# A change to a kernel

A Trainium2 kernel in Tile. Each change is traced through the code before it is run; then its result is given, and at the end why.

## The inputs

From the reference program:

~~~python
D_MODEL = 2048
BATCH = 1
SEQ = 512
DEPTH = 1
CHUNK = 64
Q_BLOCK = 128
HEAD_DIM = 64
D_MIX = D_MODEL
N_GROUPS = 4
GROUP_W = D_MIX // N_GROUPS
SB_HEADS = GROUP_W // HEAD_DIM
SB_WINDOW = 1024
DIFF_HEADS = GROUP_W // (2 * HEAD_DIM)
DIFF_WINDOW = 1024
LRU_BLOCKS = 8
LRU_BW = GROUP_W // LRU_BLOCKS
LRU_C = 8.0
LRU_CONV = 4
SC_CONV = 3
D_FF = 2 * D_MODEL
FFN_CONV = 3
N_BUCKETS = 32
MAX_DISTANCE = 128
N_IN_BLOCKS = 11
IN_COLS = N_IN_BLOCKS * GROUP_W
NORM_EPS = 1e-6
NEG_INF = -1e30
kernel_name = "hybrid_parallel_group_stream_encoder"
_drawn_inputs = setup_inputs
def setup_inputs(seed: int = 0) -> dict:
    key = jax.random.key(seed)
    ks = jax.random.split(key, 17)
    f32 = jnp.float32
    nrm = lambda k, s: jax.random.normal(k, s, dtype=f32)
    u = jax.random.uniform(ks[11], (DEPTH, GROUP_W), dtype=f32, minval=0.9, maxval=0.999)
    a0 = u ** (1.0 / LRU_C)
    return {
        "x": nrm(ks[0], (BATCH, SEQ, D_MODEL)),
        "norm_gains": 1.0 + 0.01 * nrm(ks[1], (DEPTH, 4, D_MODEL)),
        "w_in": nrm(ks[2], (DEPTH, D_MODEL, IN_COLS)) * D_MODEL ** -0.5,
        "w_out": nrm(ks[3], (DEPTH, D_MIX, D_MODEL)) * D_MIX ** -0.5,
        "rel_bias": 0.5 * nrm(ks[4], (N_BUCKETS, DIFF_HEADS)),
        "diff_lambda": 0.1 * nrm(ks[5], (DEPTH, 4, HEAD_DIM)),
        "diff_subln_g": 1.0 + 0.01 * nrm(ks[6], (DEPTH, 2 * HEAD_DIM)),
        "lru_conv_w": nrm(ks[7], (DEPTH, LRU_CONV, GROUP_W)) * LRU_CONV ** -0.5,
        "lru_conv_b": 0.01 * nrm(ks[8], (DEPTH, GROUP_W)),
        "lru_w_gate": nrm(ks[9], (DEPTH, 2, LRU_BLOCKS, LRU_BW, LRU_BW)) * LRU_BW ** -0.5,
        "lru_b_gate": 0.01 * nrm(ks[10], (DEPTH, 2, GROUP_W)),
        "lru_lambda": jnp.log(a0) - jnp.log1p(-a0),
        "sc_conv_w": nrm(ks[12], (DEPTH, SC_CONV, GROUP_W)) * SC_CONV ** -0.5,
        "ffn_w_up": nrm(ks[13], (DEPTH, D_MODEL, 2 * D_FF)) * D_MODEL ** -0.5,
        "ffn_conv_w": nrm(ks[14], (DEPTH, FFN_CONV, 2 * D_FF)) * FFN_CONV ** -0.5,
        "ffn_w_down": nrm(ks[15], (DEPTH, D_FF, D_MODEL)) * D_FF ** -0.5,
    }
def setup_inputs(seed=0):
    import zlib
    import numpy as np
    out = dict(_drawn_inputs(seed))
    spreads = {}
    factors = {'norm_gains': 3.023,
     'diff_subln_g': 64.0,
     'lru_conv_b': 15.893,
     'lru_b_gate': 64.0,
     'diff_lambda': 2.903}
    for name, (base, spread) in spreads.items():
        noise = np.random.default_rng([zlib.crc32(name.encode()), seed]).standard_normal(out[name].shape)
        drawn = base * np.exp(spread * noise) if base else spread * noise
        out[name] = __import__('jax').numpy.asarray(drawn.astype(out[name].dtype))
    for name, factor in factors.items():
        out[name] = (out[name] * factor).astype(out[name].dtype)
    return out
~~~

## The kernel

This version passes the check below. Parts that the changes do not touch are left out, as marked.

~~~python
from contextlib import ExitStack
import numpy as np
import concourse.bass as bass
import concourse.tile as tile
from concourse import mybir
from concourse._compat import with_exitstack
F32 = mybir.dt.float32
F32R = mybir.dt.float32r
AF = mybir.ActivationFunctionType
ALU = mybir.AluOpType
PSUM = bass.MemoryType.PSUM
DRAM = bass.MemoryType.DRAM
P = 128
S = 512
D = 2048
KT = D // P
FF = 2 * D
EPS = 1e-6
ALL = slice(0, S)
HALVES = (slice(0, S // 2), slice(S // 2, S))
NEG = -1e30
LAM_INIT = 0.8 - 0.6
PC = {}
_n = 0
for _name, _w in (("g", 64), ("lru_w", 16), ("lru_b", 4), ("b_gate", 8), ("lam", 4), ("sc_w", 12),
                  ("ffn_w", 192), ("sub_g", 1), ("dl", 256), ("rel", 4)):
    PC[_name] = _n
    _n += _w
NPAR = _n
CI, CT, C1, CJ, CH = 0, 128, 256, 384, 512
NCON = CH + 640
KB = {0: (0, 512), 1: (512, 384), 3: (896, 128), 2: (1024, 256)}
BANKS = ((0, 512, (0,)), (512, 512, (1, 3)), (1024, 256, (2,)))
@with_exitstack
# ... lines 35 to 40 stand in the diff
    big = ctx.enter_context(tc.tile_pool(name="big", bufs=16))
    dram = ctx.enter_context(tc.tile_pool(name="dram", bufs=1, space=DRAM))
    mm = ctx.enter_context(tc.tile_pool(name="mm", bufs=4, space=PSUM))
    pa = ctx.enter_context(tc.tile_pool(name="pa", bufs=4, space=PSUM))
    def mm_tile():
        return mm.tile([P, S], F32, name="mm")
# ... lines 47 to 53 stand in the diff
    ident = con[:, CI:CI + P]
    ones = con[:, C1:C1 + P]
    flip = con[:, CJ:CJ + P]
    def pc(name, i=0):
# ... lines 58 to 107 stand in the diff
            V.tensor_tensor(out=lo, in0=src, in1=hi.bitcast(F32), op=ALU.subtract)
        else:
            A.activation(out=hi, in_=src, func=AF.Copy, scale=scale)
            V.scalar_tensor_tensor(out=lo, in0=src, scalar=scale, in1=hi.bitcast(F32),
                                   op0=ALU.mult, op1=ALU.subtract)
    def rstd_of(ss, n, dst, tmp):
        w = dst.shape[-1]
        v = tmp()[:, 0:w]
        V.tensor_scalar(out=v, in0=ss, scalar1=1.0 / n, scalar2=EPS, op0=ALU.mult, op1=ALU.add)
        y = tmp()[:, 0:w]
        A.activation(out=y, in_=ss, func=AF.Ln, scale=1.0 / n, bias=eps)
        A.activation(out=y, in_=y, func=AF.Exp, scale=-0.5)
        V.tensor_tensor(out=v, in0=v, in1=y, op=ALU.mult)
        V.tensor_tensor(out=v, in0=v, in1=y, op=ALU.mult)
        V.tensor_scalar(out=v, in0=v, scalar1=-0.5, scalar2=1.5, op0=ALU.mult, op1=ALU.add)
        V.tensor_tensor(out=dst, in0=v, in1=y, op=ALU.mult)
    held_back = []
# ... lines 125 to 131 stand in the diff
                tc.add_manual_dep(ins.ins, i.name, mybir.DependencyInfo(
                    mybir.DependencyClass.NoSync, mybir.DependencyReason.DATA), reason="table sets")
        return ins
    act_h = [act.tile([P, S], F32R, name=f"ah{k}") for k in range(KT)]
    act_l = [act.tile([P, S], F32R, name=f"al{k}") for k in range(KT)]
    natural = list(range(KT))
    y_d = [dram.tile([P, S], F32, name=f"y_d{k}") for k in range(KT)]
    x1_d = [dram.tile([P, 4, S], F32, name=f"x1_d{q}") for q in range(4)]
    f_d = dram.tile([4, 640], F32, name="f_d")
    with ExitStack() as ph:
        t2p = ph.enter_context(tc.tile_pool(name="t2p", bufs=8))
        t5p = ph.enter_context(tc.tile_pool(name="t5p", bufs=6))
        ph1 = ph.enter_context(tc.tile_pool(name="ph1", bufs=1))
        sm = ph.enter_context(tc.tile_pool(name="sm", bufs=4))
        def t2(dt=F32):
            return t2p.tile([P, S], dt, name="t2")
        def t515():
            return t2p.tile([P, 515], F32, name="t515", bufs=2)
        def t5(dt=F32):
            return t5p.tile([P, 1280], dt, name="t5")
        def big_tile(dt=F32):
            return big.tile([P, S], dt, name="big")
        ssum = ph1.tile([P, S], F32, name="ssum")
# ... lines 155 to 163 stand in the diff
                    A.activation(out=sq, in_=xr[:, kk], func=AF.Square)
                    if c + kk == 0:
                        G.tensor_copy(out=ssum, in_=sq)
                    else:
                        G.tensor_tensor(out=ssum, in0=ssum, in1=sq, op=ALU.add)
        wg = ph1.tile([P, 8, P], F32, name="wg")
        tri_r = const.tile([P, P], F32R, name="tri_r")
        ones_r = const.tile([P, P], F32R, name="ones_r")
        rstd0 = ph1.tile([P, S], F32, name="rstd0")
        rstd0q = ph1.tile([P, S], F32, name="rstd0q")
        rcol = ph1.tile([P, 4], F32, name="rcol")
        def load_consts():
            nc.sync.dma_start(out=par[:, 64:NPAR], in_=params[:, 64:NPAR])
            nc.sync.dma_start(out=con, in_=consts[:, 0:CH])
            nc.sync.dma_start(out=wg, in_=wgate)
# ... lines 179 to 204 stand in the diff
            nc.sync.dma_start(out=y_d[k], in_=y)
        def lru_group(pair, before=None):
            xs, gs = {}, {}
            def evac(u, ps):
                b = 2 * pair + u // 2
                if u % 2 == 0:
                    xs[b] = t515()
                    V.memset(xs[b][:, 0:3], 0.0)
                    mul_rstd(xs[b][:, 3:515], ps)
                else:
                    gs[b] = big_tile()
                    mul_rstd(gs[b], ps)
            in_group(pair, evac, before=before)
            return xs, gs
        lru0 = lru_group(0, first)
        negb = ph1.tile([P, 8], F32, name="negb")
        V.tensor_scalar(out=negb, in0=par[:, PC["b_gate"]:PC["b_gate"] + 8], scalar1=-1.0, scalar2=0.0,
                        op0=ALU.mult, op1=ALU.add)
# ... lines 223 to 229 left out
        V.scalar_tensor_tensor(out=la_e, in0=lam_ap, scalar=-1.0, in1=lam_ap, op0=ALU.mult, op1=ALU.max)
        A.activation(out=la_e, in_=la_e, func=AF.Exp, scale=-1.0)
        V.tensor_scalar(out=la_s, in0=la_e, scalar1=2.0, scalar2=0.0, op0=ALU.add, op1=ALU.add)
        V.reciprocal(out=la_s, in_=la_s)
        V.tensor_tensor(out=la_s, in0=la_s, in1=la_e, op=ALU.mult)
        V.tensor_tensor(out=la_q, in0=la_s, in1=la_s, op=ALU.mult)
# ... lines 236 to 239 left out
        V.tensor_tensor(out=la_m, in0=la_m, in1=la_s, op=ALU.mult)
        V.tensor_scalar(out=la_e, in0=lam_ap, scalar1=-1.0, scalar2=0.0, op0=ALU.mult, op1=ALU.max)
        V.scalar_tensor_tensor(out=sp8, in0=la_m, scalar=2.0, in1=la_e, op0=ALU.mult, op1=ALU.add)
        V.tensor_scalar(out=sp8, in0=sp8, scalar1=8.0, scalar2=0.0, op0=ALU.mult, op1=ALU.add)
        V.tensor_scalar(out=nsp8, in0=sp8, scalar1=-1.0, scalar2=0.0, op0=ALU.mult, op1=ALU.add)
# ... lines 245 to 247 left out
        for i in range(2):
            V.tensor_tensor(out=lmp[:, i * 64:(i + 1) * 64], in0=par[:, dl + 128 * i:dl + 128 * i + 64],
                            in1=par[:, dl + 128 * i + 64:dl + 128 * i + 128], op=ALU.mult)
            V.reduce_sum(out=lm[:, i:i + 1], in_=lmp[:, i * 64:(i + 1) * 64], axis=mybir.AxisListType.X)
        A.activation(out=lm, in_=lm, func=AF.Exp)
        lam = ph1.tile([P, 1], F32, name="lam")
        V.scalar_tensor_tensor(out=lam, in0=lm[:, 0:1], scalar=LAM_INIT, in1=lm[:, 1:2],
                               op0=ALU.add, op1=ALU.subtract)
# ... lines 256 to 276 stand in the diff
                    T.matmul(ps, lhsT=wg[:, gi * 4 + b, :], rhs=xc, start=True, stop=True)
                    e = big_tile()
                    order_act(A.activation(out=e, in_=ps, func=AF.Exp, scale=-1.0,
                                           bias=negb[:, gi * 4 + b:gi * 4 + b + 1]))
                    V.tensor_scalar(out=e, in0=e, scalar1=1.0, scalar2=0.0, op0=ALU.add, op1=ALU.add)
                    V.reciprocal(out=e, in_=e)
                    sig.append(e)
                a = big_tile()
                A.activation(out=a, in_=sig[0], func=AF.Exp, scale=nsp8[:, b:b + 1])
                th = sig[0]
                A.activation(out=th, in_=sig[0], func=AF.Tanh, scale=sp8[:, b:b + 1])
                V.tensor_tensor(out=xc, in0=xc, in1=sig[1], op=ALU.mult)
                a2 = sig[1]
# ... lines 290 to 305 stand in the diff
                mul_rstd(t, ps, rstd0q if u % 2 == 0 else rstd0)
                dst.setdefault(u // 2, []).append(t)
            in_group(g, evac)
        def v_group(g, dst):
            def evac(u, ps):
# ... lines 311 to 386 stand in the diff
                    rows = slice(64 * m, 64 * m + 64)
                    lg = pa_tile()
                    T.matmul(lg[:, 0:w], lhsT=q[rows, i * P:(i + 1) * P], rhs=k[rows, 0:w], start=True, stop=True)
                    pt = t2()
                    mx = sm.tile([P, 4], F32, name="mx")
                    V.tensor_tensor_reduce(out=pt[:, 0:w], in0=lg[:, 0:w], in1=TT[h][:, 512 - w:512], scale=1.0,
# ... lines 393 to 399 stand in the diff
                V.tensor_tensor(out=rs[1][:, 3:4], in0=rs[1][:, 3:4], in1=lam, op=ALU.mult)
                V.tensor_scalar(out=p[1][:, 0:w], in0=p[1][:, 0:w], scalar1=rs[1][:, 3:4], scalar2=0.0,
# ... lines 402 to 457 stand in the diff
            t = t2()
            V.tensor_scalar(out=t, in0=cb[:, 1:513], scalar1=pc("sc_w", 3 * b), scalar2=0.0,
                            op0=ALU.mult, op1=ALU.add)
            for j in (1, 2):
# ... lines 462 to 468 stand in the diff
                if kind == "c":
                    t = t515()
                    V.memset(t[:, 0:3], 0.0)
                    mul_rstd(t[:, 3:515], ps)
                else:
                    t = big_tile()
                    mul_rstd(t, ps)
                sc[(kind, b)] = t
            in_group(8 + gi, evac, Y_ORDER if gi == 2 else natural)
            done = [b for b in range(4) if all((kd, b) in sc for kd in "cxb")]
            for b in done:
# ... lines 480 to 485 stand in the diff
        ph2 = ph.enter_context(tc.tile_pool(name="ph2", bufs=1))
        def t2(dt=F32):
# ... lines 488 to 498 stand in the diff
                self.acc = ph2.tile([P, S // 2], F32, name="ss", bufs=4)
            def add(self, src):
                sq = t1()
                A.activation(out=sq, in_=src, func=AF.Square)
                if self.n == 0:
                    self.first = sq
# ... lines 505 to 525 stand in the diff
                m = mg[k][:, ts]
                V.tensor_tensor(out=m, in0=m, in1=rstd1[:, ts], op=ALU.mult)
                V.tensor_tensor(out=x1, in0=x1, in1=m, op=ALU.add)
# ... lines 529 to 551 stand in the diff
            ub, conv = {}, {}
            def evac(half, u, ps, ts):
                if ts.start == 0:
                    ub[half, u] = ffp.tile([P, 514], F32, name="ub", bufs=5)
                    V.memset(ub[half, u][:, 0:2], 0.0)
                t = ub[half, u]
                V.tensor_tensor(out=t[:, 2 + ts.start:2 + ts.stop], in0=ps, in1=rstd2[:, ts], op=ALU.mult)
                if ts.stop < S:
                    return
                ch = 3 * (half * 32 + 4 * j + u)
                y = t2()
                V.tensor_scalar(out=y, in0=t[:, 0:512], scalar1=pc("ffn_w", ch), scalar2=0.0,
                                op0=ALU.mult, op1=ALU.add)
                for i in (1, 2):
                    V.scalar_tensor_tensor(out=y, in0=t[:, i:i + 512], scalar=pc("ffn_w", ch + i), in1=y,
                                           op0=ALU.mult, op1=ALU.add)
                if half == 0:
                    A.activation(out=y, in_=y, func=AF.Gelu_apprx_tanh)
                    conv[u] = y
                else:
                    V.tensor_tensor(out=y, in0=y, in1=conv[u], op=ALU.mult)
                    split(y, gh[:, u], gl[:, u])
# ... lines 574 to 581 left out
        acc = [None] * KT
        ss3 = [SumSq(), SumSq()]
        def down_group(j, g, ts, hf=None):
            def evac(u, ps):
                k = 4 * g + u
                if j == 0:
                    acc[k] = big.tile([P, S], F32, name="big")
# ... lines 589 to 602 stand in the diff
                                       op0=ALU.mult, op1=ALU.mult)
                (G if k % 8 < 5 else V).tensor_tensor(out=t, in0=t, in1=x1s[k][:, ts], op=ALU.add)
                nc.sync.dma_start(out=out[hf, k], in_=t)
        up(0)
        for j in range(NJ - 1):
            up(j + 1)
            for g in range(4):
                down_group(j, g, ALL)
        x1s = [act.tile([P, S], F32, name=f"ah{k}") for k in range(KT)]
        for k in range(KT):
            nc.sync.dma_start(out=x1s[k], in_=x1_d[k // 4][:, k % 4])
# ... lines 614 to 620 stand in the diff
    (("x", 1), ("b", 1), ("c", 2), ("x", 2)),
    (("b", 2), ("c", 3), ("x", 3), ("b", 3)),
)
def _buckets():
# ... lines 625 to 627 left out
    rel = np.arange(-511, 129)
    out = np.zeros(rel.shape, np.int64)
    for first, b in starts:
# ... lines 631 to 647 left out
def _layout(x, norm_gains, w_in, w_out, rel_bias, diff_lambda, diff_subln_g, lru_conv_w, lru_conv_b,
            lru_w_gate, lru_b_gate, lru_lambda, sc_conv_w, ffn_w_up, ffn_conv_w, ffn_w_down):
    cols = lambda a: np.asarray(a).reshape(-1, P).T
    par = np.zeros((P, NPAR), np.float32)
# ... lines 652 to 655 left out
    put("lru_w", taps(lru_conv_w[0]))
# ... lines 657 to 663 left out
    put("rel", rel_bias)
    wg = np.zeros((P, 8, P), np.float32)
    for g in range(2):
        for n in range(8):
            r = 64 * (n % 2)
            wg[r:r + 64, g * 4 + n // 2, r:r + 64] = lru_w_gate[0, g, n]
# ... lines 670 to 677 stand in the diff
    win[10] = win[10][y_pairs]
    nat = lambda n: [tuple(range(4 * i, 4 * i + 4)) for i in range(n)]
    dn = _chunks(ffn_w_down[0], nat(4))
    return {
        "xT": np.ascontiguousarray(x[0].T).reshape(KT, P, S),
        "params": par,
        "consts": _constants(),
# ... lines 685 to 690 left out
def kernel(**inputs):
# ... lines 692 to 696 left out
    for name, a in named.items():
        arrays[f"in_{name}_dram"] = a
        args.append(nc.dram_tensor(f"in_{name}_dram", a.shape, mybir.dt.from_np(a.dtype), kind="ExternalInput").ap())
    args.append(nc.dram_tensor("out_0_dram", (2, KT, P, S // 2), F32, kind="ExternalOutput").ap())
# ... lines 701 to 705 left out
~~~

## The check

Each version is built for the chip and then run in the instruction-level simulator with its race detector on. The run must end, and the outputs must be finite and agree with the reference within bounds. A version can fail by a data race, a semaphore race, a deadlock, NaN or inf, wrong values, a read of memory that it has not written, or a refusal by the build. The simulator fills memory that was never written with NaN and refuses most reads of bytes that still belong to an earlier tile. Tile gives a tile its slot at its first write; tiles of one tag take their slots in the order in which the code first writes them, while other ready work may be reordered; a deadlock over slots is found when the kernel is built.

## Change 1, to the kernel above

~~~diff
--- before.py
+++ after.py
@@ -35,6 +35,7 @@
 def trunk(ctx: ExitStack, tc: tile.TileContext, xT, params, consts, wgate, w_in, w_out, w_up, w_dn, out):
     nc = tc.nc
     V, A, G, T = nc.vector, nc.scalar, nc.gpsimd, nc.tensor
+    ctx.enter_context(tc.manual_schedule(engines={mybir.EngineType.PE}))
     const = ctx.enter_context(tc.tile_pool(name="const", bufs=1))
     act = ctx.enter_context(tc.tile_pool(name="act", bufs=1))
     wp = ctx.enter_context(tc.tile_pool(name="wp", bufs=3))
@@ -47,7 +48,8 @@
     def pa_tile():
         return pa.tile([P, S], F32, name="pa")
     par = const.tile([P, NPAR], F32, name="par")
-    nc.sync.dma_start(out=par[:, 0:64], in_=params[:, 0:64])
+    with tc.high_priority():
+        nc.sync.dma_start(out=par[:, 0:64], in_=params[:, 0:64])
     con = const.tile([P, CH], F32, name="con")
     eps = const.tile([P, 1], F32, name="eps")
     V.memset(eps, EPS)
@@ -58,50 +60,56 @@
         return par[:, PC[name] + i:PC[name] + i + 1]
     def gain(i, k):
         return pc("g", i * KT + k)
-    def chunk(src):
+    def chunk(src, pieces=1):
         with tc.high_priority():
             raw = wp.tile([P, 2, S], F32, name="w_raw")
-            nc.sync.dma_start(out=raw, in_=src)
             hi = wp.tile([P, 2, S], F32R, name="w_hi")
             lo = wp.tile([P, 2, S], F32R, name="w_lo")
-            A.copy(out=hi, in_=raw)
-            V.tensor_tensor(out=lo, in0=raw, in1=hi.bitcast(F32), op=ALU.subtract)
+            for i in range(pieces):
+                sl = slice(2 * i // pieces, 2 * (i + 1) // pieces)
+                nc.sync.dma_start(out=raw[:, sl], in_=src[:, sl])
+                A.copy(out=hi[:, sl], in_=raw[:, sl])
+                V.tensor_tensor(out=lo[:, sl], in0=raw[:, sl], in1=hi[:, sl].bitcast(F32), op=ALU.subtract)
         return hi, lo
+    beside = {}
+    clock = [0]
+    def at(block, fn):
+        assert block >= clock[0], (block, clock[0])
+        beside.setdefault(block, []).append(fn)
+    def tick():
+        clock[0] += 1
+        for fn in beside.pop(clock[0], ()):
+            fn()
+    def flush():
+        while beside:
+            tick()
     def matmul3(ps, sh, sl, mh, ml, first, last):
         T.matmul(ps, lhsT=sh, rhs=mh, start=first, stop=False)
         T.matmul(ps, lhsT=sh, rhs=ml, start=False, stop=False)
         T.matmul(ps, lhsT=sl, rhs=mh, start=False, stop=last)
-    def group(chunks, hi, lo, order, evac, pool_tile=mm_tile, ts=ALL, before=None):
+    def group(chunks, hi, lo, order, evac, pool_tile=mm_tile, ts=ALL, before=None, tokens_out=False):
         n = len(chunks)
         w = ts.stop - ts.start
         pss = [pool_tile()[:, 0:w] for _ in range(4)]
         for c in range(n):
             if before is not None:
                 before(c)
-            wh, wl = chunk(chunks[c])
-            for u in range(4):
+            fine = before is not None and c == 0
+            wh, wl = chunk(chunks[c], 2 if fine else 1)
+            for u, kk in ([(u, kk) for kk in range(2) for u in range(4)] if fine else
+                          [(u, kk) for u in range(4) for kk in range(2)]):
                 us = slice(u * P, (u + 1) * P)
-                for kk in range(2):
-                    k = order[2 * c + kk]
-                    matmul3(pss[u], wh[:, kk, us], wl[:, kk, us], hi[k][:, ts], lo[k][:, ts],
-                            c == 0 and kk == 0, c == n - 1 and kk == 1)
-                if c == n - 1:
+                k = order[2 * c + kk]
+                first, last = c == 0 and kk == 0, c == n - 1 and kk == 1
+                if tokens_out:
+                    matmul3(pss[u], hi[k][:, us], lo[k][:, us], wh[:, kk], wl[:, kk], first, last)
+                else:
+                    matmul3(pss[u], wh[:, kk, us], wl[:, kk, us], hi[k][:, ts], lo[k][:, ts], first, last)
+                if last:
                     with tc.high_priority():
                         evac(u, pss[u])
-    def group_n(chunks, hi, lo, order, evac):
-        n = len(chunks)
-        pss = [mm_tile() for _ in range(4)]
-        for c in range(n):
-            wh, wl = chunk(chunks[c])
-            for u in range(4):
-                us = slice(u * P, (u + 1) * P)
-                for kk in range(2):
-                    k = order[2 * c + kk]
-                    matmul3(pss[u], hi[k][:, us], lo[k][:, us], wh[:, kk], wl[:, kk],
-                            c == 0 and kk == 0, c == n - 1 and kk == 1)
-                if c == n - 1:
-                    with tc.high_priority():
-                        evac(u, pss[u])
+                if kk == 1:
+                    tick()
     def split(src, hi, lo, scale=None):
         if scale is None:
             A.copy(out=hi, in_=src)
@@ -125,7 +133,7 @@
     def traced():
         return len(nc.cur_bb.bb.instructions)
     def after_act(mark):
-        held_back[:] = [i for i in list(nc.cur_bb.bb.instructions)[mark:] if i.engine == mybir.EngineType.Activation]
+        held_back[:] = [i for i in list(nc.cur_bb.bb.instructions)[mark:] if type(i).__name__ == "InstActivation"]
     def order_act(ins):
         for i in held_back:
             if i.name != ins.ins.name:
@@ -155,9 +163,12 @@
         def load_x(c):
             with tc.high_priority():
                 xr = t5()[:, 0:2 * S].rearrange("p (k t) -> p k t", k=2)
-                nc.sync.dma_start(out=xr, in_=xT[2 * c:2 * c + 2].rearrange("k p t -> p k t"))
+                if c > 0:
+                    nc.sync.dma_start(out=xr, in_=xT[2 * c:2 * c + 2].rearrange("k p t -> p k t"))
                 for kk in range(2):
                     k = 2 * c + kk
+                    if c == 0:
+                        nc.sync.dma_start(out=xr[:, kk], in_=xT[k])
                     split(xr[:, kk], act_h[k], act_l[k], gain(0, k))
                 for kk in range(2):
                     sq = t2()
@@ -179,26 +190,25 @@
             A.copy(out=tri_r, in_=con[:, CT:CT + P])
             A.copy(out=ones_r, in_=ones)
         def norm0():
+            ps = pa_tile()
+            T.matmul(ps, lhsT=ones, rhs=ssum, start=True, stop=True)
             with tc.high_priority():
-                ps = pa_tile()
-                T.matmul(ps, lhsT=ones, rhs=ssum, start=True, stop=True)
                 rstd_of(ps, D, rstd0, t2)
-                V.tensor_scalar(out=rstd0q, in0=rstd0, scalar1=0.125, scalar2=0.0, op0=ALU.mult, op1=ALU.add)
-                ps = pa_tile()
-                for tb in range(4):
-                    T.matmul(ps[:, tb:tb + 1], lhsT=rstd0[:, tb * P:(tb + 1) * P], rhs=ident[:, 0:1],
-                             start=True, stop=True)
-                V.tensor_copy(out=rcol, in_=ps[:, 0:4])
+            V.tensor_scalar(out=rstd0q, in0=rstd0, scalar1=0.125, scalar2=0.0, op0=ALU.mult, op1=ALU.add)
+        def norm0_columns():
+            ps = pa_tile()
+            for tb in range(4):
+                T.matmul(ps[:, tb:tb + 1], lhsT=rstd0[:, tb * P:(tb + 1) * P], rhs=ident[:, 0:1],
+                         start=True, stop=True)
+            V.tensor_copy(out=rcol, in_=ps[:, 0:4])
         def first(c):
             load_x(c)
             if c == 2:
                 load_consts()
-            if c == 7:
-                norm0()
+        at(31, norm0)
+        at(50, norm0_columns)
         def in_group(g, evac, order=natural, **kw):
             group([w_in[g, c] for c in range(8)], act_h, act_l, order, evac, **kw)
-        def in_group_n(g, evac):
-            group_n([w_in[g, c] for c in range(8)], act_h, act_l, natural, evac)
         def mul_rstd(dst, ps, r=None):
             V.tensor_tensor(out=dst, in0=ps, in1=rstd0 if r is None else r, op=ALU.mult)
         def store_y(k, y):
@@ -256,21 +266,26 @@
         gsub = ph1.tile([P, 1], F32, name="gsub")
         V.tensor_scalar(out=gsub, in0=pc("sub_g"), scalar1=1.0 - LAM_INIT, scalar2=0.0,
                         op0=ALU.mult, op1=ALU.add)
-        for pair in range(2):
-            xs, gs = lru0 if pair == 0 else lru_group(1)
+        def lru(pair, xs, gs):
+            t0 = clock[0]
             mark = traced()
-            for b in (2 * pair, 2 * pair + 1):
-                A.activation(out=gs[b], in_=gs[b], func=AF.Gelu_apprx_tanh)
-            after_act(mark)
             keep = {}
-            for b in (2 * pair, 2 * pair + 1):
-                xb = xs[b]
-                xc = t2()
-                V.tensor_scalar(out=xc, in0=xb[:, 0:512], scalar1=pc("lru_w", 4 * b), scalar2=pc("lru_b", b),
-                                op0=ALU.mult, op1=ALU.add)
-                for j in range(1, 4):
-                    V.scalar_tensor_tensor(out=xc, in0=xb[:, j:j + 512], scalar=pc("lru_w", 4 * b + j), in1=xc,
-                                           op0=ALU.mult, op1=ALU.add)
+            blocks = (2 * pair, 2 * pair + 1)
+            def conv():
+                for b in blocks:
+                    order_act(A.activation(out=gs[b], in_=gs[b], func=AF.Gelu_apprx_tanh))
+                after_act(mark)
+                for b in blocks:
+                    xb = xs[b]
+                    xc = t2()
+                    V.tensor_scalar(out=xc, in0=xb[:, 0:512], scalar1=pc("lru_w", 4 * b), scalar2=pc("lru_b", b),
+                                    op0=ALU.mult, op1=ALU.add)
+                    for j in range(1, 4):
+                        V.scalar_tensor_tensor(out=xc, in0=xb[:, j:j + 512], scalar=pc("lru_w", 4 * b + j), in1=xc,
+                                               op0=ALU.mult, op1=ALU.add)
+                    keep[b] = xc
+            def gates(b):
+                xc = keep[b]
                 sig = []
                 for gi in range(2):
                     ps = pa_tile()
@@ -290,16 +305,35 @@
                 V.tensor_tensor(out=a2, in0=a, in1=a, op=ALU.mult)
                 V.scalar_tensor_tensor(out=a2, in0=a2, scalar=1.0, in1=th, op0=ALU.add, op1=ALU.mult)
                 keep[b] = (a, a2, xc)
-            after_act(mark)
-            for b in (2 * pair, 2 * pair + 1):
-                a, a2, xc = keep[b]
-                order_act(A.activation(out=a2, in_=a2, func=AF.Sqrt))
-                V.tensor_tensor(out=xc, in0=xc, in1=a2, op=ALU.mult)
-                V.tensor_tensor_scan(out=a, data0=a, data1=xc, initial=0.0, op0=ALU.mult, op1=ALU.add)
-                y = t2()
-                V.tensor_tensor(out=y, in0=a, in1=gs[b], op=ALU.mult)
-                store_y(8 + b, y)
-            after_act(mark)
+            def scan():
+                after_act(mark)
+                for b in blocks:
+                    a, a2, xc = keep[b]
+                    order_act(A.activation(out=a2, in_=a2, func=AF.Sqrt))
+                    V.tensor_tensor(out=xc, in0=xc, in1=a2, op=ALU.mult)
+                    V.tensor_tensor_scan(out=a, data0=a, data1=xc, initial=0.0, op0=ALU.mult, op1=ALU.add)
+                    y = t2()
+                    V.tensor_tensor(out=y, in0=a, in1=gs[b], op=ALU.mult)
+                    store_y(8 + b, y)
+                after_act(mark)
+            at(t0 + 1, conv)
+            at(t0 + 6, lambda: gates(blocks[0]))
+            at(t0 + 10, lambda: gates(blocks[1]))
+            at(t0 + 16, scan)
+        lru(0, *lru0)
+        lru(1, *lru_group(1))
+        TT = [ph1.tile([P, S], F32, name=f"TT{h}") for h in range(4)]
+        def bias_values():
+            onehot = t5()[0:32, 0:640]
+            nc.sync.dma_start(out=onehot, in_=consts[0:32, CH:CH + 640])
+            fb = t5()[0:4, 0:640]
+            for c0, cw in ((0, 512), (512, 128)):
+                ps = pa_tile()
+                T.matmul(ps[0:4, 0:cw], lhsT=par[0:32, PC["rel"]:PC["rel"] + 4], rhs=onehot[:, c0:c0 + cw],
+                         start=True, stop=True)
+                V.tensor_copy(out=fb[:, c0:c0 + cw], in_=ps[0:4, 0:cw])
+            nc.sync.dma_start(out=f_d, in_=fb)
+        at(clock[0] + 26, bias_values)
         def qk_group(g, dst):
             def evac(u, ps):
                 t = big_tile()
@@ -311,76 +345,103 @@
                 t = big_tile()
                 A.activation(out=t, in_=ps, func=AF.Copy, scale=rcol[:, u:u + 1])
                 dst.append(t)
-            in_group_n(g, evac)
-        def stick(pr, q, k, vs):
-            o = pa_tile()
-            for e in range(2):
-                rows = slice(64 * e, 64 * e + 64)
-                h = 2 * pr + e
-                na, sp, ls = t5(), t5(), t5()
-                pz = []
-                for c0, cw, kbs in BANKS:
-                    z = pa_tile()
-                    for kb in kbs:
-                        off, w = KB[kb]
-                        T.matmul(z[:, off - c0:off - c0 + w], lhsT=k[rows, kb * P:(kb + 1) * P],
-                                 rhs=q[rows, kb * P:512], start=kb == kbs[0], stop=kb == kbs[-1])
-                    cs = slice(c0, c0 + cw)
+            in_group(g, evac, tokens_out=True)
+        def stick(t0, pr, e, q, k, vs):
+            rows = slice(64 * e, 64 * e + 64)
+            h = 2 * pr + e
+            st = {}
+            def mask(t, kb):
+                off = KB[kb][0]
+                G.affine_select(out=t[:, off:off + P], in_=t[:, off:off + P], pattern=[[1, P]],
+                                compare_op=ALU.is_gt, fill=0.0, base=0, channel_multiplier=-1)
+            def logits(bank):
+                c0, cw, kbs = BANKS[bank]
+                if not st:
+                    for n in ("na", "sp", "ls"):
+                        st[n] = t5()
+                    st["sh"], st["sl"] = t5(F32R), t5(F32R)
+                na, sp, ls, sh, sl = (st[n] for n in ("na", "sp", "ls", "sh", "sl"))
+                z = pa_tile()
+                for kb in kbs:
+                    off, w = KB[kb]
+                    T.matmul(z[:, off - c0:off - c0 + w], lhsT=k[rows, kb * P:(kb + 1) * P],
+                             rhs=q[rows, kb * P:512], start=kb == kbs[0], stop=kb == kbs[-1])
+                cs = slice(c0, c0 + cw)
+                with tc.issue_after(pre[0].ins):
                     A.activation(out=na[:, cs], in_=z[:, 0:cw], func=AF.Abs)
                     A.activation(out=na[:, cs], in_=na[:, cs], func=AF.Exp, scale=-1.0)
                     A.activation(out=na[:, cs], in_=na[:, cs], func=AF.Ln, bias=1.0)
-                    V.scalar_tensor_tensor(out=sp[:, cs], in0=z[:, 0:cw], scalar=0.0, in1=na[:, cs],
-                                           op0=ALU.max, op1=ALU.add)
-                    V.scalar_tensor_tensor(out=ls[:, cs], in0=z[:, 0:cw], scalar=0.0, in1=na[:, cs],
-                                           op0=ALU.min, op1=ALU.subtract)
-                for kb in range(4):
-                    off = KB[kb][0]
-                    G.affine_select(out=sp[:, off:off + P], in_=sp[:, off:off + P], pattern=[[1, P]],
-                                    compare_op=ALU.is_gt, fill=0.0, base=0, channel_multiplier=-1)
-                sh, sl = t5(F32R), t5(F32R)
-                A.copy(out=sh, in_=sp)
-                V.tensor_tensor(out=sl, in0=sp, in1=sh.bitcast(F32), op=ALU.subtract)
-                for c0, cw, kbs in BANKS:
-                    cum = pa_tile()
-                    todo = []
-                    for kb in kbs:
-                        off, w = KB[kb]
-                        for part in (sh, sl):
-                            todo.append((off - c0, w, tri_r, part[:, off:off + w]))
-                            for k2 in range(kb + 1, 4):
-                                o2, w2 = KB[k2]
-                                todo.append((off - c0 + w - w2, w2, ones_r, part[:, o2:o2 + w2]))
-                    for n, (o0, w, st, mv) in enumerate(todo):
-                        T.matmul(cum[:, o0:o0 + w], lhsT=st, rhs=mv, start=n == 0, stop=n == len(todo) - 1)
-                    V.tensor_tensor(out=ls[:, c0:c0 + cw], in0=ls[:, c0:c0 + cw], in1=cum[:, 0:cw],
-                                    op=ALU.subtract)
-                A.activation(out=ls, in_=ls, func=AF.Exp)
-                for kb in range(4):
-                    off = KB[kb][0]
-                    G.affine_select(out=ls[:, off:off + P], in_=ls[:, off:off + P], pattern=[[1, P]],
-                                    compare_op=ALU.is_gt, fill=0.0, base=0, channel_multiplier=-1)
+                V.scalar_tensor_tensor(out=sp[:, cs], in0=z[:, 0:cw], scalar=0.0, in1=na[:, cs],
+                                       op0=ALU.max, op1=ALU.add)
+                for kb in kbs:
+                    mask(sp, kb)
+                V.scalar_tensor_tensor(out=ls[:, cs], in0=z[:, 0:cw], scalar=0.0, in1=na[:, cs],
+                                       op0=ALU.min, op1=ALU.subtract)
+                A.copy(out=sh[:, cs], in_=sp[:, cs])
+                V.tensor_tensor(out=sl[:, cs], in0=sp[:, cs], in1=sh[:, cs].bitcast(F32), op=ALU.subtract)
+            def sums(bank):
+                c0, cw, kbs = BANKS[bank]
+                cum = pa_tile()
+                todo = []
+                for kb in kbs:
+                    off, w = KB[kb]
+                    for part in (st["sh"], st["sl"]):
+                        todo.append((off - c0, w, tri_r, part[:, off:off + w]))
+                        for k2 in range(kb + 1, 4):
+                            o2, w2 = KB[k2]
+                            todo.append((off - c0 + w - w2, w2, ones_r, part[:, o2:o2 + w2]))
+                for n, (o0, w, stat, mv) in enumerate(todo):
+                    T.matmul(cum[:, o0:o0 + w], lhsT=stat, rhs=mv, start=n == 0, stop=n == len(todo) - 1)
+                ls = st["ls"][:, c0:c0 + cw]
+                V.tensor_tensor(out=ls, in0=ls, in1=cum[:, 0:cw], op=ALU.subtract)
+                with tc.issue_after(pre[0].ins):
+                    A.activation(out=ls, in_=ls, func=AF.Exp)
+                for kb in kbs:
+                    mask(st["ls"], kb)
+            def values():
+                o = pa_tile()
                 for kb in range(4):
                     off, w = KB[kb]
-                    T.matmul(o[rows, kb * P:512], lhsT=vs[kb][:, 64 * h:64 * h + 64], rhs=ls[:, off:off + w],
-                             start=kb == 0, stop=kb == 3)
-            y = t2()
-            A.copy(out=y, in_=o)
-            store_y(pr, y)
-        pre = order_act(A.preload_act_table_set("natural_log_exp_and_others"))
-        qk, vs = {}, []
-        qk_group(2, qk)
-        v_group(3, vs)
-        for pr in range(2):
-            with tc.issue_after(pre.ins):
-                stick(pr, qk[pr][0], qk[pr][1], vs)
-        qk = {}
-        qk_group(4, qk)
-        for pr in range(2):
-            with tc.issue_after(pre.ins):
-                stick(2 + pr, qk[pr][0], qk[pr][1], vs)
-        def diff(h, q, k, vd):
-            o = pa_tile()
-            for i in range(4):
+                    T.matmul(o[rows, kb * P:512], lhsT=vs[kb][:, 64 * h:64 * h + 64],
+                             rhs=st["ls"][:, off:off + w], start=kb == 0, stop=kb == 3)
+                if e == 0:
+                    ys[pr] = t2()
+                A.copy(out=ys[pr][rows], in_=o[rows])
+                if e == 1:
+                    store_y(pr, ys.pop(pr))
+            for n, bank in enumerate((1, 2, 0)):
+                at(t0 + n, lambda bank=bank: logits(bank))
+            for n, bank in enumerate((2, 1, 0)):
+                at(t0 + 6 + n, lambda bank=bank: sums(bank))
+            at(t0 + 11, values)
+        pre = []
+        def preload():
+            pre.append(order_act(A.preload_act_table_set("natural_log_exp_and_others")))
+        at(clock[0] + 22, preload)
+        ys, vs = {}, []
+        v_group(2, vs)
+        t0 = 0
+        for g, prs in ((3, (0, 1)), (4, (2, 3))):
+            qk = {}
+            qk_group(g, qk)
+            t0 = max(t0, clock[0] + 2)
+            for i, pr in enumerate(prs):
+                for e in range(2):
+                    stick(t0, pr, e, qk[i][0], qk[i][1], vs)
+                    t0 += 12
+        hks = {}
+        def bias_load(h):
+            hks[h] = t2()
+            fv = f_d[h:h + 1, 0:1]
+            nc.sync.dma_start(out=hks[h], in_=bass.AP(fv.tensor, fv.offset, [[1, P], [1, S]]))
+        def bias_flip(h):
+            ps = pa_tile()
+            T.matmul(ps, lhsT=flip, rhs=hks.pop(h), start=True, stop=True)
+            V.tensor_copy(out=TT[h], in_=ps)
+            V.memset(TT[h][0:64, 448:512], NEG)
+        def diff(t0, h, q, k, vd):
+            st = {}
+            def probs(i):
                 w = P * (i + 1)
                 p, rs = [], []
                 for m in range(2):
@@ -393,7 +454,9 @@
                                            scalar=-3.0e38, op0=ALU.add, op1=ALU.max, accum_out=mx[:, 0:1])
                     V.tensor_scalar(out=mx[:, 1:2], in0=mx[:, 0:1], scalar1=-1.0, scalar2=0.0,
                                     op0=ALU.mult, op1=ALU.add)
-                    A.activation(out=pt[:, 0:w], in_=pt[:, 0:w], func=AF.Exp, bias=mx[:, 1:2], accum_out=mx[:, 2:3])
+                    with tc.issue_after(pre[0].ins):
+                        A.activation(out=pt[:, 0:w], in_=pt[:, 0:w], func=AF.Exp, bias=mx[:, 1:2],
+                                     accum_out=mx[:, 2:3])
                     V.reciprocal(out=mx[:, 3:4], in_=mx[:, 2:3])
                     p.append(pt)
                     rs.append(mx)
@@ -402,56 +465,50 @@
                                 op0=ALU.mult, op1=ALU.add)
                 V.scalar_tensor_tensor(out=p[0][:, 0:w], in0=p[0][:, 0:w], scalar=rs[0][:, 3:4], in1=p[1][:, 0:w],
                                        op0=ALU.mult, op1=ALU.subtract)
+                st["p"] = p[0]
+            def flips(i):
+                w = P * (i + 1)
                 ps = pa_tile()
                 for kb in range(i + 1):
-                    T.transpose(out=ps[:, kb * P:(kb + 1) * P], in_=p[0][:, kb * P:(kb + 1) * P], identity=ident)
-                at = t2()
-                A.copy(out=at[:, 0:w], in_=ps[:, 0:w])
+                    T.transpose(out=ps[:, kb * P:(kb + 1) * P], in_=st["p"][:, kb * P:(kb + 1) * P], identity=ident)
+                st["at"] = t2()
+                A.copy(out=st["at"][:, 0:w], in_=ps[:, 0:w])
+            def values(i):
+                if i == 0:
+                    st["o"] = pa_tile()
                 for kb in range(i + 1):
-                    T.matmul(o[:, i * P:(i + 1) * P], lhsT=vd[kb][:, h * P:(h + 1) * P],
-                             rhs=at[:, kb * P:(kb + 1) * P], start=kb == 0, stop=kb == i)
-            ot = t2()
-            A.copy(out=ot, in_=o)
-            sq = t2()
-            A.activation(out=sq, in_=o, func=AF.Square)
-            ps = pa_tile()
-            T.matmul(ps, lhsT=ones, rhs=sq, start=True, stop=True)
-            r = sq
-            rstd_of(ps, P, r, t2)
-            V.scalar_tensor_tensor(out=ot, in0=ot, scalar=gsub, in1=r, op0=ALU.mult, op1=ALU.mult)
-            store_y(4 + h, ot)
-        onehot = t5()[0:32, 0:640]
-        nc.sync.dma_start(out=onehot, in_=consts[0:32, CH:CH + 640])
-        fb = t5()[0:4, 0:640]
-        for c0, cw in ((0, 512), (512, 128)):
-            ps = pa_tile()
-            T.matmul(ps[0:4, 0:cw], lhsT=par[0:32, PC["rel"]:PC["rel"] + 4], rhs=onehot[:, c0:c0 + cw],
-                     start=True, stop=True)
-            V.tensor_copy(out=fb[:, c0:c0 + cw], in_=ps[0:4, 0:cw])
-        nc.sync.dma_start(out=f_d, in_=fb)
-        TT = []
+                    T.matmul(st["o"][:, i * P:(i + 1) * P], lhsT=vd[kb][:, h * P:(h + 1) * P],
+                             rhs=st["at"][:, kb * P:(kb + 1) * P], start=kb == 0, stop=kb == i)
+                if i == 3:
+                    st["ot"], st["sq"] = t2(), t2()
+                    A.copy(out=st["ot"], in_=st["o"])
+                    A.activation(out=st["sq"], in_=st["o"], func=AF.Square)
+            def norm():
+                ps = pa_tile()
+                T.matmul(ps, lhsT=ones, rhs=st["sq"], start=True, stop=True)
+                with tc.issue_after(pre[0].ins):
+                    rstd_of(ps, P, st["sq"], t2)
+                V.scalar_tensor_tensor(out=st["ot"], in0=st["ot"], scalar=gsub, in1=st["sq"],
+                                       op0=ALU.mult, op1=ALU.mult)
+                store_y(4 + h, st["ot"])
+            for i in range(4):
+                at(t0 + 7 * i, lambda i=i: probs(i))
+                at(t0 + 7 * i + 5, lambda i=i: flips(i))
+                at(t0 + 7 * i + 8, lambda i=i: values(i))
+            at(t0 + 32, norm)
         for h in range(4):
-            hk = t2()
-            fv = f_d[h:h + 1, 0:1]
-            nc.sync.dma_start(out=hk, in_=bass.AP(fv.tensor, fv.offset, [[1, P], [1, S]]))
-            ps = pa_tile()
-            T.matmul(ps, lhsT=flip, rhs=hk, start=True, stop=True)
-            tt = ph1.tile([P, S], F32, name=f"TT{h}")
-            V.tensor_copy(out=tt, in_=ps)
-            V.memset(tt[0:64, 448:512], NEG)
-            TT.append(tt)
-        qk, vd = {}, []
-        qk_group(5, qk)
-        v_group(6, vd)
-        for h in range(2):
-            with tc.issue_after(pre.ins):
-                diff(h, qk[h][0], qk[h][1], vd)
-        qk = {}
-        qk_group(7, qk)
-        for h in range(2):
-            with tc.issue_after(pre.ins):
-                diff(2 + h, qk[h][0], qk[h][1], vd)
-        sc = {}
+            at(clock[0] + 4 + 2 * h, lambda h=h: bias_load(h))
+            at(clock[0] + 14 + 2 * h, lambda h=h: bias_flip(h))
+        vd = []
+        v_group(5, vd)
+        for g, hs in ((6, (0, 1)), (7, (2, 3))):
+            qk = {}
+            qk_group(g, qk)
+            t0 = max(t0, clock[0] + 2)
+            for i, h in enumerate(hs):
+                diff(t0, h, qk[i][0], qk[i][1], vd)
+                t0 += 28
+        sc, y_sc = {}, {}
         def sc_done(b):
             cb, xb, bb = sc[("c", b)], sc[("x", b)], sc[("b", b)]
             V.tensor_tensor(out=cb[:, 3:515], in0=cb[:, 3:515], in1=xb, op=ALU.mult)
@@ -462,7 +519,7 @@
                 V.scalar_tensor_tensor(out=t, in0=cb[:, 1 + j:513 + j], scalar=pc("sc_w", 3 * b + j), in1=t,
                                        op0=ALU.mult, op1=ALU.add)
             V.tensor_tensor(out=t, in0=t, in1=bb, op=ALU.mult)
-            store_y(12 + b, t)
+            y_sc[12 + b] = t
         for gi, units in enumerate(SC_ORDER):
             def evac(u, ps, units=units):
                 kind, b = units[u]
@@ -480,6 +537,15 @@
                 sc_done(b)
                 for kd in "cxb":
                     sc.pop((kd, b))
+        assert not beside
+        for k in Y_ORDER:
+            with tc.high_priority():
+                if k in y_sc:
+                    yr = y_sc[k]
+                else:
+                    yr = big_tile()
+                    nc.sync.dma_start(out=yr, in_=y_d[k])
+                split(yr, act_h[k], act_l[k])
     with ExitStack() as ph:
         t2p = ph.enter_context(tc.tile_pool(name="t2f", bufs=10))
         ffp = ph.enter_context(tc.tile_pool(name="ffp", bufs=2))
@@ -488,11 +554,6 @@
             return t2p.tile([P, S], dt, name="f2")
         def t1(dt=F32):
             return t2p.tile([P, S // 2], dt, name="f1", bufs=10)
-        for k in Y_ORDER:
-            with tc.high_priority():
-                yr = t2()
-                nc.sync.dma_start(out=yr, in_=y_d[k])
-                split(yr, act_h[k], act_l[k])
         class SumSq:
             def __init__(self):
                 self.n = 0
@@ -505,21 +566,25 @@
                 elif self.n < KT - 1:
                     G.tensor_tensor(out=self.acc, in0=self.first if self.n == 1 else self.acc, in1=sq, op=ALU.add)
                 else:
-                    self.ps = pa_tile()[:, 0:S // 2]
-                    T.matmul(self.ps, lhsT=ones, rhs=self.acc, start=True, stop=False)
-                    T.matmul(self.ps, lhsT=ones, rhs=sq, start=False, stop=True)
+                    self.last = sq
                 self.n += 1
+                return self.n == KT
+            def rstd(self, dst):
+                ps = pa_tile()[:, 0:S // 2]
+                T.matmul(ps, lhsT=ones, rhs=self.acc, start=True, stop=False)
+                T.matmul(ps, lhsT=ones, rhs=self.last, start=False, stop=True)
+                rstd_of(ps, D, dst, t1)
         rstd1 = ph2.tile([P, S], F32, name="rstd1")
         rstd2 = ph2.tile([P, S], F32, name="rstd2")
         rstd3 = ph2.tile([P, S], F32, name="rstd3")
         ss1 = [SumSq(), SumSq()]
-        mg = [big.tile([P, S], F32, name="big") for _ in range(KT)]
+        mg = {}
         xs = [ffp.tile([P, 4, S], F32, name="gh" if q % 2 == 0 else "gl") for q in range(4)]
         for q in range(4):
             nc.sync.dma_start(out=xs[q], in_=xT[4 * q:4 * q + 4].rearrange("k p t -> p k t"))
         def residual(hf):
             ts = HALVES[hf]
-            rstd_of(ss1[hf].ps, D, rstd1[:, ts], t1)
+            ss1[hf].rstd(rstd1[:, ts])
             ss2 = SumSq()
             for k in range(KT):
                 x1 = xs[k // 4][:, k % 4, ts]
@@ -529,23 +594,24 @@
                 split(x1, act_h[k][:, ts], act_l[k][:, ts], gain(2, k))
             for k in range(KT):
                 ss2.add(xs[k // 4][:, k % 4, ts])
-            rstd_of(ss2.ps, D, rstd2[:, ts], t1)
+            at(clock[0] + 40, lambda: ss2.rstd(rstd2[:, ts]))
             if hf == 1:
                 for q in range(4):
                     nc.sync.dma_start(out=x1_d[q], in_=xs[q])
         def out_group(g, hfs, ts, pool_tile):
             def evac(u, ps):
                 k = 4 * g + u
+                if k not in mg:
+                    mg[k] = big.tile([P, S], F32, name="big")
                 A.activation(out=mg[k][:, ts], in_=ps, func=AF.Copy, scale=gain(1, k))
                 for hf in hfs:
-                    ss1[hf].add(ps if len(hfs) == 1 else ps[:, HALVES[hf]])
+                    if ss1[hf].add(ps if len(hfs) == 1 else ps[:, HALVES[hf]]):
+                        at(clock[0] + 4, lambda: residual(hf))
             group([w_out[g, c] for c in range(8)], act_h, act_l, Y_ORDER, evac, pool_tile, ts)
         for g in range(3):
             out_group(g, (0, 1), ALL, mm_tile)
         out_group(3, (0,), HALVES[0], mm_tile)
-        residual(0)
         out_group(3, (1,), HALVES[1], mm_tile)
-        residual(1)
         NJ = FF // S
         Gs = {}
         def up(j):
@@ -589,14 +655,14 @@
                     A.copy(out=acc[k], in_=ps)
                 else:
                     V.tensor_tensor(out=acc[k][:, ts], in0=acc[k][:, ts], in1=ps, op=ALU.add)
-                if hf is not None:
-                    ss3[hf].add(acc[k][:, ts])
+                if hf is not None and ss3[hf].add(acc[k][:, ts]):
+                    at(clock[0] + 4, lambda: finish(hf))
             gh, gl = Gs[j]
             group([w_dn[j, g, c] for c in range(2)], gh, gl, [0, 1, 2, 3], evac,
                   mm_tile if g % 2 == 0 else pa_tile, ts)
         def finish(hf):
             ts = HALVES[hf]
-            rstd_of(ss3[hf].ps, D, rstd3[:, ts], t1)
+            ss3[hf].rstd(rstd3[:, ts])
             for k in range(KT):
                 t = acc[k][:, ts]
                 V.scalar_tensor_tensor(out=t, in0=t, scalar=gain(3, k), in1=rstd3[:, ts],
@@ -614,7 +680,7 @@
         for hf in range(2):
             for g in range(4):
                 down_group(NJ - 1, g, HALVES[hf], hf)
-            finish(hf)
+        flush()
 Y_ORDER = [8, 9, 10, 11, 0, 1, 2, 3, 4, 5, 6, 7, 12, 13, 14, 15]
 SC_ORDER = (
     (("c", 0), ("x", 0), ("b", 0), ("c", 1)),
@@ -670,8 +736,8 @@
     B = {n: 4 * i for i, n in enumerate(("sq", "sk", "sv", "dq", "dk", "dv", "lx", "lg", "b", "c", "x"))}
     two = lambda p, q, i: (B[p] + i, B[q] + i, B[p] + i + 1, B[q] + i + 1)
     four = lambda p: tuple(B[p] + i for i in range(4))
-    groups = [two("lx", "lg", 0), two("lx", "lg", 2), two("sq", "sk", 0), four("sv"), two("sq", "sk", 2),
-              two("dq", "dk", 0), four("dv"), two("dq", "dk", 2)]
+    groups = [two("lx", "lg", 0), two("lx", "lg", 2), four("sv"), two("sq", "sk", 0), two("sq", "sk", 2),
+              four("dv"), two("dq", "dk", 0), two("dq", "dk", 2)]
     groups += [tuple(B[kd] + b for kd, b in u) for u in SC_ORDER]
     win = _chunks(w_in[0], groups)
     y_pairs = [k // 2 for k in Y_ORDER[::2]]
~~~

### Trace

1. The hunks, in order.
- `trunk` gets `manual_schedule` on PE, so TensorE keeps the traced order. The `par` load gets high priority.
- `chunk` may load in two pieces. `at`, `tick` and `flush` with `clock` and `beside` are new. `group` absorbs `group_n` through `tokens_out` and calls `tick()` after each `kk == 1`.
- `after_act` filters on `InstActivation`. `load_x` splits its first DMA.
- `norm0` moves from `before(7)` to `at(31, norm0)`. `norm0_columns` (writes `rcol`) is at 50. Tiles: `ssum`, `rstd0`, `rstd0q`, pool `pa`.
- The LRU is cut into `conv`, `gates` and `scan` at block times. `bias_values` moves earlier.
- `stick` and `diff` are cut into pieces at block times (tags `t5`, `t2`, `pa`, `mx`), and `pre` becomes a list.
- The y reload moves before the end of phase 1, with `y_sc` taken straight from SBUF.
- `SumSq.rstd`, `residual` and `finish` are deferred, and `mg` is created lazily. `flush()` closes the kernel.
- `_layout` reorders the groups.

2. How the clock runs. `in_group` passes `[w_in[g, c] for c in range(8)]`, so n = 8. Each chunk has eight (u, kk) pairs, and `if kk == 1: tick()` fires four times. In chunk 0 of the first group `fine` is true and the order is kk outer, so the four ticks come in the second half; the count is still 4. A group is 32 ticks. After chunk 0 the clock is 4, after chunk 3 it is 16, and after chunk 6 it is 28.

3. Split loads: with `pieces` = 2, slices are 0:1 and 1:2. Each is loaded, copied and subtracted before its matmuls. With `pieces` = 1 the slice is 0:2. In the fine order, the `c == 0 and kk == 0` start comes first in each of the four separate PSUM tiles. This closes.

4. `norm0` in the first group. `lru0 = lru_group(0, first)` runs with `before=first`. At c = 7 the clock is 28, and `before(7)` calls `load_x(7)`, which adds the last two squares to `ssum`. Then:
- u = 0, kk = 0: no tick.
- u = 0, kk = 1: `last` is true, so `evac(0, pss[0])` is called, then `tick()` gives 29.
- u = 1: `evac(1)`, then the clock is 30.
- u = 2: `evac(2)`, then the clock is 31, and `beside.pop(31)` runs `norm0`.
- u = 3: `evac(3)`.

5. Question: what does `evac(0)` read? In `lru_group`, an even u gives `xs[b] = t515()`, a memset of columns 0:3, and `mul_rstd(xs[b][:, 3:515], ps)`. `mul_rstd` is `V.tensor_tensor(out=dst, in0=ps, in1=rstd0 if r is None else r, ...)`. Here r is None, so `in1` is `rstd0`. `evac(1)` does the same into `gs[0]`, and `evac(2)` into `xs[1]`.

6. Question: is `rstd0` written by anything earlier? It is created by `rstd0 = ph1.tile(...)`, with no memset. Its only printed writer is `rstd_of(ps, D, rstd0, t2)` in `norm0`, whose last line is `V.tensor_tensor(out=dst, ...)`. Before the change `if c == 7: norm0()` ran inside `before(7)`, ahead of all four evacuations. That call is removed, and the replacement is traced after the third one.

7. Could the scheduler put the write ahead? Dependencies come from the traced access history. A write traced after a read is a write-after-read, which holds the writer behind the reader. `tc.high_priority()` changes priority, not that edge, and `evac` itself is high priority. The three multiplications take `rstd0` with no producer. PE order gives no help either: the `ones` × `ssum` matmul is traced after the last matmul of `pss[2]`.

8. Could `ticks` be ahead of the count in step 2, so that 31 falls earlier? `tick` is called only in `group` and `flush`, and `clock = [0]` is fresh; no group precedes `lru0`. Even `at(29, ...)` would land after `evac(0)`. Only `evac(3)` sees a written `rstd0`. The finding stands: blocks 0 and 1 of the LRU branch read unwritten bytes.

9. Remaining phase 1 times. `lru(0)` has t0 = 32: conv 33, gates 38 and 42, scan 48. `norm0_columns` at 50 sets `rcol` before `v_group(2)` evacuates from 92. `lru(1)` has t0 = 64: conv 65, scan 80. `t515` has two buffers; pair 1 is evacuated from 60, after the reads of pair 0 at 33. `preload` is at 86 and `bias_values` at 90. The first stick is at 130, so `pre[0]` exists by then.

10. Sticks start at 130, 142, 154, 166, then 178, 190, 202, 214; the last `values` is at 225. The five `t5` tiles of a head are last read by `values` at t0 + 11, before the next head's first write at t0 + 12, within six buffers. Bias loads run at 164 to 170 and flips at 174 to 180, after `f_d` is stored at 90. Diffs start at 226, 254, 282, 310. The last `norm` is at 342, while the three SC groups end at 352, so `assert not beside` holds.

11. `big` has 16 buffers. At 220 to 224, `vs`, `vd` and the group 6 q/k make 12. Group 7 evacuates from 252, after `vs` is last read at 225. This fits.

12. `_layout`: group 2 becomes `four("sv")`, 3 becomes sq/sk 0, 5 becomes `four("dv")`, and 6 becomes dq/dk 0. These match `v_group(2)`, `qk_group(3)`, `v_group(5)` and `qk_group(6)`.

13. Residual. With c0 the clock at the last evacuation of the first half group, `residual(0)` runs at c0 + 4 and writes half 0 of `act_h` while the next group reads half 1. `residual(1)` runs at c0 + 36, inside `up(0)`. The call order and pools of `up` are in left-out lines 574 to 581, so that part cannot be settled. Each `hf` captured by the lambdas belongs to its own `evac` or `down_group` call, and `add` returns true only at `KT`, so late binding does no harm. `finish(0)` falls in a g = 0 group that uses `mm`, leaving `pa` free.

14. Weighing. The read of `rstd0` by `evac(0)`, `evac(1)` and `evac(2)` before `norm0` holds on every schedule and is met in the first group, ahead of anything in `up`. The memory was never written at that point, so the failure should be reported as such a read; NaN spreading through `xs` and `gs` would be the same fault seen later. The forecast is a read of unwritten memory.

Verdict before the run: it reads memory that it has not written, or goes out of bounds (chance of passing: 4 in 100).

### Result

The version read memory that it had not written, or went out of bounds.

~~~text
RuntimeError: Attempt to read data for sbuf tensor rstd0_151 (id: 45) accessed memory that's uninitialized
~~~

## Why change 1 failed

Another version passed the same check. Against the failing version:

~~~diff
--- before.py
+++ after.py
@@ -202,10 +202,11 @@
                          start=True, stop=True)
             V.tensor_copy(out=rcol, in_=ps[:, 0:4])
         def first(c):
-            load_x(c)
+            for n in ((0, 1) if c == 0 else (c + 1,) if c < 7 else ()):
+                load_x(n)
             if c == 2:
                 load_consts()
-        at(31, norm0)
+        at(28, norm0)
         at(50, norm0_columns)
         def in_group(g, evac, order=natural, **kw):
             group([w_in[g, c] for c in range(8)], act_h, act_l, order, evac, **kw)
~~~

`evac(0)`, `evac(1)` and `evac(2)` of `lru_group(0, first)` call `mul_rstd`, whose default operand is `rstd0`. Its only writer is `rstd_of(ps, D, rstd0, t2)` in `norm0`. Each chunk ticks four times, so the clock is 28 after chunk 6. In chunk 7 each evacuation runs before its own `tick()`, so 29 and 30 pass and `at(31, norm0)` fires after `evac(2)`. Three multiplications are traced before any write, and tracing order fixes the dependency. The message names `rstd0`. Which of the reads was stopped is not named; likely the first, in `evac(0)`.

In the earlier passing kernel, `if c == 7: norm0()` ran in `before(7)`, ahead of all four evacuations.

The repair cures it in two parts. `at(28, norm0)` fires at the last tick of chunk 6. The new loop in `first` loads one chunk ahead, so `load_x(7)` runs at c = 6 and `ssum` holds all 16 squares by then. With 28 alone it would hold 14.

The rule comes from the code and the message. A chip would be harmed: the code gives the three multiplications no producer, so they would use whatever the SBUF holds (not run).

The trace in hindsight. Steps 4 to 6 decided it: the clock was counted to 31, `evac(2)` placed before it, and the only writer of `rstd0` found in `norm0`. The counts 28, 29, 30, 31 hold on recount, and the message names the same tensor.

Step 10 is false in "The five `t5` tiles of a head are last read by `values` at t0 + 11": `values` reads only `st["ls"]`. `sh` and `sl` are last read by `sums` at t0 + 8, and `na` and `sp` by `logits` at t0 + 2.

Step 13 left `up` open because its lines are left out. The failing run does not settle that doubt, but the repaired version passes with those lines untouched, which settles it for the simulator.

To carry over. When a producer is moved from a call before a chunk to a block counter, count the ticks against the first consumer, noting whether the consumer runs before its own tick. Then check that the producer's inputs are complete at the new count.
